# A change to a kernel

A Trainium2 kernel in raw Bass. Each change is traced through the code before it is run; then its result is given, and at the end why.

## The inputs

From the reference program:

~~~python
D_MODEL = 1024
BATCH = 1
SEQ = 1024
DEPTH = 1
CHUNK = 64
MIX_WIDTH = D_MODEL
LRU_WIDTH = MIX_WIDTH // 2
LRU_HEADS = 8
LRU_HEAD_DIM = LRU_WIDTH // LRU_HEADS
CONV_WIDTH = 4
LRU_C = 8.0
ATTN_WIDTH = MIX_WIDTH - LRU_WIDTH
FOX_HEADS = 8
FOX_HEAD_DIM = ATTN_WIDTH // FOX_HEADS
Q_BLOCK = 128
IN_COLS = 2 * LRU_WIDTH + 3 * ATTN_WIDTH + FOX_HEADS
PEER_HEADS = 8
PEER_NKEYS = 128
PEER_N_EXPERTS = PEER_NKEYS * PEER_NKEYS
PEER_QDIM = 256
PEER_HALF = PEER_QDIM // 2
PEER_TOPK = 16
PEER_TOKEN_BLOCK = 128
RMS_EPS = 1e-6
kernel_name = 'hymba_rglru_fox_peer_block'
_drawn_inputs = setup_inputs
def setup_inputs(seed: int = 0) -> dict:
    key = jax.random.key(seed)
    ks = jax.random.split(key, 24)
    f32 = jnp.float32
    def nrm(k, shape, scale):
        return jax.random.normal(k, shape, f32) * scale
    a0 = jax.random.uniform(ks[9], (DEPTH, LRU_WIDTH), f32, 0.9, 0.999)
    return {
        'x': nrm(ks[0], (BATCH, SEQ, D_MODEL), 1.0),
        'norm1_g': 1.0 + nrm(ks[1], (DEPTH, D_MODEL), 0.01),
        'w_in': nrm(ks[2], (DEPTH, D_MODEL, IN_COLS), D_MODEL ** -0.5),
        'conv_w': nrm(ks[3], (DEPTH, CONV_WIDTH, LRU_WIDTH), CONV_WIDTH ** -0.5),
        'conv_b': nrm(ks[4], (DEPTH, LRU_WIDTH), 0.01),
        'lru_wa': nrm(ks[5], (DEPTH, LRU_HEADS, LRU_HEAD_DIM, LRU_HEAD_DIM), LRU_HEAD_DIM ** -0.5),
        'lru_ba': nrm(ks[6], (DEPTH, LRU_WIDTH), 0.01),
        'lru_wx': nrm(ks[7], (DEPTH, LRU_HEADS, LRU_HEAD_DIM, LRU_HEAD_DIM), LRU_HEAD_DIM ** -0.5),
        'lru_bx': nrm(ks[8], (DEPTH, LRU_WIDTH), 0.01),
        'lru_lambda': jnp.log(a0) - jnp.log1p(-a0),
        'fox_bf': jax.random.uniform(ks[10], (DEPTH, FOX_HEADS), f32, 1.0, 4.0),
        'gn_lru_g': 1.0 + nrm(ks[11], (DEPTH, LRU_WIDTH), 0.01),
        'gn_fox_g': 1.0 + nrm(ks[12], (DEPTH, ATTN_WIDTH), 0.01),
        'w_out': nrm(ks[13], (DEPTH, MIX_WIDTH, D_MODEL), MIX_WIDTH ** -0.5),
        'norm2_g': 1.0 + nrm(ks[14], (DEPTH, D_MODEL), 0.01),
        'peer_wq': nrm(ks[15], (DEPTH, D_MODEL, PEER_HEADS * PEER_QDIM), D_MODEL ** -0.5),
        'peer_subkeys': nrm(ks[16], (DEPTH, PEER_HEADS, 2, PEER_NKEYS, PEER_HALF), PEER_HALF ** -0.5),
        'peer_u': nrm(ks[17], (DEPTH, PEER_N_EXPERTS, D_MODEL), D_MODEL ** -0.5),
        'peer_v': nrm(ks[18], (DEPTH, PEER_N_EXPERTS, D_MODEL), 0.25),
        'final_g': 1.0 + nrm(ks[19], (D_MODEL,), 0.01),
    }
def setup_inputs(seed=0):
    import zlib
    import numpy as np
    out = dict(_drawn_inputs(seed))
    spreads = {}
    factors = {'norm1_g': 3.656,
     'lru_ba': 33.072,
     'lru_bx': 31.805,
     'gn_lru_g': 40.191,
     'gn_fox_g': 41.646,
     'norm2_g': 37.623,
     'final_g': 32.132,
     'conv_b': 7.257}
    for name, (base, spread) in spreads.items():
        noise = np.random.default_rng([zlib.crc32(name.encode()), seed]).standard_normal(out[name].shape)
        drawn = base * np.exp(spread * noise) if base else spread * noise
        out[name] = __import__('jax').numpy.asarray(drawn.astype(out[name].dtype))
    for name, factor in factors.items():
        out[name] = (out[name] * factor).astype(out[name].dtype)
    return out
~~~

## The kernel

This version passes the check below. Parts that the changes do not touch are left out, as marked.

~~~python
from contextlib import ExitStack
import concourse.bass as bass
from concourse import mybir
ALU = mybir.AluOpType
ACT = mybir.ActivationFunctionType
AX_X = mybir.AxisListType.X
F32 = mybir.dt.float32
F32R = mybir.dt.float32r
BF16 = mybir.dt.bfloat16
U32 = mybir.dt.uint32
I32 = mybir.dt.int32
P = 128
# ... lines 13 to 23 left out
        self.engine, self.semaphore, self.count, self.base = engine, semaphore, 0, 0
# ... lines 25 to 53 left out
def split_high(act, nc, m, i):
    act.wait_ge(m.w_in[i % 2], 16 * (i // 2 + 1))
    nc.scalar.activation(m.w_hi[:, i % 2], m.w[:, i % 2], ACT.Copy).then_inc(m.w_hi_done, 1)
def three_terms(nc, m, to, i, half):
    KT = m.d.D // P
    cols = slice(half * HALF, (half + 1) * HALF)
    terms = [(w, part, k) for w, part in ((m.w_hi, 0), (m.w_hi, 1), (m.w_lo, 0)) for k in range(KT)]
# ... lines 61 to 63 left out
def project(nc, d, m, sem):
    D, S, G = d.D, d.S, d.GROUP
    KT, NT, CT = D // P, S // P, G // P
    HD = d.LHD
    CHUNKS = 2 * CT
    X_RING = 4
    with ExitStack() as own_memory:
        sb = lambda n, s, t=F32: own_memory.enter_context(nc.sbuf_tensor(n, s, t))
# ... lines 72 to 75 left out
        wf = sb("w_forget", [P, KT, d.FH])
        wf_hi, wf_lo = sb("w_forget_hi", [P, KT, d.FH], F32R), sb("w_forget_lo", [P, KT, d.FH], F32R)
# ... lines 78 to 80 left out
        turned = ps("turned1", [P, 2, KT, P])
# ... lines 82 to 93 left out
        with nc.Block() as block:
# ... lines 95 to 131 left out
            def _(act):
                A = nc.scalar.activation
                def high(b):
                    act.wait_ge(turned_done, b + 1)
                    A(m.hh[:, 0, :, b * P:(b + 1) * P], turned[:, b % 2], ACT.Copy).then_inc(high_done, 1)
                for b in range(NT):
# ... lines 138 to 143 left out
                    if b:
                        high(b - 1)
                    if b in (2, 3):
                        split_high(act, nc, m, b - 2)
                high(NT - 1)
                act.wait_ge(small_in, 32)
                A(wf_hi[:], wf[:], ACT.Copy).then_inc(forget_hi, 1)
                for n, (i, half) in enumerate(items):
                    act.wait_ge(product_done, n + 1)
                    g, c = divmod(i, CT)
                    to, func, pad = (m.xrT, ACT.Copy, d.PAD) if g == 0 else (m.gateT, ACT.Gelu_apprx_tanh, 0)
# ... lines 155 to 165 left out
            def _(dve):
                v = nc.vector
                own = Done(dve, dve1)
                def low(b):
                    dve.wait_ge(high_done, b + 1)
                    cols = slice(b * P, (b + 1) * P)
                    v.tensor_tensor(m.hh[:, 1, :, cols], turned[:, b % 2], m.hh[:, 0, :, cols].bitcast(F32), ALU.subtract
                                    ).then_inc(low_done, 1)
                def split_low(i):
                    dve.wait_ge(m.w_hi_done, i + 1)
                    v.tensor_tensor(m.w_lo[:, i % 2], m.w[:, i % 2], m.w_hi[:, i % 2].bitcast(F32), ALU.subtract
# ... lines 177 to 179 left out
                for b in range(NT):
# ... lines 181 to 188 left out
                    if b:
                        low(b - 1)
                    if b in (3, 4):
                        split_low(b - 3)
                low(NT - 1)
                dve.wait_ge(forget_hi, 1)
                v.tensor_tensor(wf_lo[:], wf[:], wf_hi[:].bitcast(F32), ALU.subtract).then_inc(forget_lo, 1)
# ... lines 196 to 198 left out
            def _(pe):
                def turn(b):
# ... lines 201 to 203 left out
                    for k in range(KT):
# ... lines 205 to 224 left out
                for half in range(2):
# ... lines 226 to 228 left out
                    terms = [(w, part, k) for w, part in ((wf_hi, 0), (wf_hi, 1), (wf_lo, 0)) for k in range(KT)]
# ... lines 230 to 233 left out
def recur(nc, d, m, sem):
    S, CT, NT, KT, FH, HD = d.S, d.GROUP // P, d.S // P, d.D // P, d.FH, d.FHD
# ... lines 236 to 239 left out
    with ExitStack() as own_memory:
        sb = lambda n, s, t=F32: own_memory.enter_context(nc.sbuf_tensor(n, s, t))
# ... lines 242 to 266 left out
        with nc.Block() as block:
# ... lines 268 to 273 left out
            def _(pool):
                pool.memset(m.values[:], 1.0).then_inc(ones_set, 1)
                for i in range(FIRST + 2, CHUNKS):
                    pool.wait_ge(m.w_hi_done, i + 1)
                    pool.tensor_tensor(m.w_lo[:, i % 2], m.w[:, i % 2], m.w_hi[:, i % 2].bitcast(F32), ALU.subtract
# ... lines 279 to 317 left out
            def _(act):
                own = Done(act, act2)
                A = nc.scalar.activation
                def evict(i, half):
# ... lines 322 to 326 left out
                    A(to, product[:, n % 4], ACT.Copy, scale=d.QSCALE if which == 0 else 1.0).then_inc(product_read, 1)
# ... lines 328 to 330 left out
                def keep_v(p):
# ... lines 332 to 334 left out
                    A(m.values[:, :, p, 0:HD], turned[:, :, 0:HD], ACT.Copy)
                    A(m.values[:, :, p, P:P + HD], turned[:, :, HD:P], ACT.Copy).then_inc(v_kept, 1)
# ... lines 337 to 378 left out
            def _(dve):
# ... lines 380 to 417 left out
                own.link(v.tensor_tensor(fs, fs, fa, ALU.subtract))
# ... lines 419 to 430 left out
def attend(nc, d, m, sem):
    S, CT, NT, FH, HD = d.S, d.GROUP // P, d.S // P, d.FH, d.FHD
# ... lines 433 to 439 left out
    LOGIT_BANKS, PROBS, SLOTS, HALF0 = 3, 6, 3, 4
# ... lines 441 to 447 left out
    with ExitStack() as own_memory:
        sb = lambda n, s, t=F32: own_memory.enter_context(nc.sbuf_tensor(n, s, t))
# ... lines 450 to 452 left out
        q_both, k_twice = sb("q_hi_and_lo", [P, SLOTS, S], F32R), sb("k_hi_twice", [P, SLOTS, S], F32R)
        q_more, k_more = sb("q_hi_and_rows", [P, SLOTS, S], F32R), sb("k_lo_and_rows", [P, SLOTS, S], F32R)
# ... lines 455 to 457 left out
        f_hi, f_lo = q_both[0:FH, SLOTS - 1], k_twice[0:FH, SLOTS - 1]
# ... lines 459 to 482 left out
        after = {0: [("lru", 0)], 1: [("lru", 1)], 2: [("lru", 2)], 3: [("fox", 0)], 4: [("lru", 3)],
                 5: [("fox", 1)], 6: [("fox", 2)]}
        with nc.Block() as block:
# ... lines 486 to 489 left out
            def _(pool):
# ... lines 491 to 516 left out
                def set_later_rows():
                    later_slots = slice(1, SLOTS)
# ... lines 519 to 522 left out
                def copy(h):
                    here, there = half_rows(h)
                    s = h % SLOTS
# ... lines 526 to 552 left out
            def _(pe):
# ... lines 554 to 569 left out
                def row_logits(h, i):
                    t, kh = PIECES[i]
                    s = h % SLOTS
# ... lines 573 to 592 left out
                def key_logits(h, i):
                    half, j = KEY_TILES[i]
                    n, s = ST * h + i, h % SLOTS
# ... lines 596 to 610 left out
                def weigh(h, i):
# ... lines 612 to 615 left out
                    if j == 0:
                        if h:
                            pe.wait_ge(fox_done, 2 * h - 1 + half)
                        else:
                            pe.wait_ge(f_kept, 2 * SLOTS)
# ... lines 621 to 650 left out
            def _(act):
                A = nc.scalar.activation
                def keep_forget(slots):
                    for half, cols in enumerate(halves(2)):
                        act.wait_ge(f_placed, half + 1)
                        for slot in slots:
                            A(k_more[F_ROWS, slot, cols], mixed[F_ROWS, half], ACT.Copy).then_inc(f_kept, 1)
                def high(h):
                    here, there = half_rows(h)
                    s, p = h % SLOTS, h // 2
                    if h >= SLOTS:
                        act.wait_ge(logitT_made, ST * (h - SLOTS + 1))
                    A(k_twice[here, s], m.k[here, p], ACT.Copy).then_inc(high_done, 1)
                    A(q_both[here, s], m.q[here, p], ACT.Copy).then_inc(high_done, 1)
# ... lines 665 to 679 left out
                high(0)
                act.wait_ge(rows_set, 3)
                keep_forget([0])
                high(1)
                act.wait_ge(masked, ROWS_LATER)
                keep_forget(range(1, SLOTS))
                high(2)
                read = []
                for h in range(FH):
                    for i in range(ST):
                        exp(h, i)
                        if i == 2 and h >= 1 and h + 2 < FH:
                            high(h + 2)
# ... lines 693 to 695 left out
                        if h == FH - 2 and i == 1:
                            act.wait_ge(sums_made, 1)
                            act.wait_ge(masked, ROWS_LATER + 1)
                            A(m.square_sums[:, 0, :, 0], sums[:, 0:NT], ACT.Copy).then_inc(sums_read, 1)
                square("fox", PAIRS - 1)
                act.wait_ge(sums_made, 3)
                A(m.square_sums[:, 1].rearrange("p t a -> p a t"),
                  sums[:, NT:3 * NT].rearrange("p (a t) -> p a t", a=2), ACT.Copy).then_inc(sums_read, 1)
            @block.vector
            def _(dve):
                v = nc.vector
                def low(h):
                    here, there = half_rows(h)
                    s, p = h % SLOTS, h // 2
                    dve.wait_ge(high_done, 2 * h + 2)
                    if h >= SLOTS:
                        dve.wait_ge(logitT_made, ST * (h - SLOTS + 1))
                    v.tensor_tensor(k_more[0:HD, s], m.k[here, p], k_twice[here, s].bitcast(F32), ALU.subtract
                                    ).then_inc(low_done, 1)
                    v.tensor_tensor(q_both[there, s], m.q[here, p], q_both[here, s].bitcast(F32), ALU.subtract
                                    ).then_inc(low_done, 1)
# ... lines 717 to 730 left out
                def split_tops(h):
# ... lines 732 to 740 left out
                    v.tensor_tensor(lo, raw[:, h % 2, 0:NT], hi, ALU.subtract).then_inc(tops_done, 1)
                def place_tops(h):
# ... lines 743 to 745 left out
                    v.scalar_tensor_tensor(
                        out=q_more[MAX_ROWS, h % SLOTS].rearrange("p (t n) -> p t n", n=P),
# ... lines 748 to 763 left out
                v.tensor_tensor(f_lo[:], m.forget[:], f_hi[:].bitcast(F32), ALU.subtract).then_inc(f_split, 1)
# ... lines 765 to 768 left out
                low(0)
# ... lines 770 to 776 left out
                low(1)
                low(2)
                for h in range(FH):
# ... lines 780 to 789 left out
                    if h >= 1 and h + 2 < FH:
                        low(h + 2)
# ... lines 792 to 796 left out
def mix_out(nc, d, m, sem):
    D, S, G = d.D, d.S, d.GROUP
    NT, CT, KT = S // P, G // P, D // P
    with ExitStack() as own_memory:
        sb = lambda n, s, t=F32: own_memory.enter_context(nc.sbuf_tensor(n, s, t))
# ... lines 802 to 804 left out
        x2 = sb("x2_row", [P, 2, D])
# ... lines 806 to 812 left out
        turned = ps("turned_h2", [P, 2, KT, P])
# ... lines 814 to 827 left out
        with nc.Block() as block:
            @block.gpsimd
            def _(pool):
                for n in range(2):
                    pool.wait_ge(m.wq_in[n], 16)
                    pool.tensor_copy(m.wq_hi[:, n], m.wq[:, n]).then_inc(m.wq_hi_done, 1)
                    pool.wait_ge(m.wq_hi_done, n + 1)
                    pool.tensor_tensor(m.wq_lo[:, n], m.wq[:, n], m.wq_hi[:, n].bitcast(F32), ALU.subtract
                                       ).then_inc(m.wq_lo_done, 1)
            @block.sync
            def _(sp):
                for b in range(NT):
# ... lines 840 to 844 left out
                    if b in (2, 3):
                        sp.dma_start(m.wq[:, b - 2], d.peer_wq[:, (b - 2) * P:(b - 1) * P].rearrange("(k p) n -> p k n", p=P)
                                     ).then_inc(m.wq_in[b - 2], 16)
                    if b >= 2:
                        sp.dma_start(d.x2[(b - 2) * P:(b - 1) * P, :], x2[:, b % 2]).then_inc(x2_stored[b % 2], 16)
                for b in (NT - 2, NT - 1):
                    sp.wait_ge(dve4, added(b, X2))
                    sp.dma_start(d.x2[b * P:(b + 1) * P, :], x2[:, b % 2]).then_inc(x2_stored[b % 2], 16)
# ... lines 853 to 855 left out
            def _(act):
# ... lines 857 to 859 left out
                for b in range(NT):
# ... lines 861 to 863 left out
                    A(squares[:], x2[:, b % 2], ACT.Square, accum_out=ssq[:, b:b + 1]).then_inc(squared, 1)
# ... lines 865 to 867 left out
                    A(columns(0, b), turned[:, b % 2], ACT.Copy).then_inc(h2_hi, 1)
            @block.vector
            def _(dve):
# ... lines 871 to 878 left out
                def add_groups(b):
# ... lines 880 to 884 left out
                    own.link(v.scalar_tensor_tensor(out=x2[:, s], in0=out_lru[:].rearrange("p a b -> p (a b)"),
# ... lines 886 to 889 left out
                    own.link(v.scalar_tensor_tensor(out=x2[:, s], in0=out_fox[:].rearrange("p a b -> p (a b)"),
                                                    scalar=rgroup[:, 1, b:b + 1], in1=x2[:, s],
                                                    op0=ALU.mult, op1=ALU.add))
                def normalize(b):
# ... lines 894 to 901 left out
                    own.link(v.scalar_tensor_tensor(out=h2_of(b), in0=x2[:, s], scalar=r2[:, b:b + 1],
                                                    in1=gain2[:], op0=ALU.mult, op1=ALU.mult))
                    assert own.count == normalizing(b) + ROWS
                def low(b):
                    dve.wait_ge(h2_hi, b + 1)
                    own.link(v.tensor_tensor(columns(1, b), turned[:, b % 2], columns(0, b).bitcast(F32), ALU.subtract))
                add_groups(0)
                add_groups(1)
                for b in range(NT):
                    normalize(b)
                    low(b)
# ... lines 913 to 916 left out
            def _(pe):
# ... lines 918 to 928 left out
                def turn(b):
                    pe.wait_ge(dve4, normalizing(b) + ROWS)
                    for k in range(KT):
# ... lines 932 to 1027 left out
def decode_heads(v, own, m, g, heads, place, line, part):
# ... lines 1029 to 1042 left out
    own.link(v.scalar_tensor_tensor(out=part, in0=place, scalar=float(STAIR_STARTS[-1]), in1=line,
                                    op0=ALU.subtract, op1=ALU.mult))
    own.mark(v.tensor_tensor(row, row, part, ALU.add))
    own.link(v.tensor_tensor(col, col, part, ALU.add))
    own.link(v.tensor_tensor(col, place, col, ALU.subtract))
# ... lines 1048 to 1059 left out
def score(nc, d, m, sem):
    D, S, NK, PH = d.D, d.S, d.NK, d.PH
    KT, NT, HP, F = D // P, S // P, 2 * d.PH, m.ROWS_TILES
    FROM = F * P
    DENSE = (S - FROM) // 2
    PIECES = [(0, FROM), (FROM, FROM + DENSE), (FROM + DENSE, S)]
    ITEMS = [(n, 0) for n in range(HP)] + [(n, piece) for n in range(HP) for piece in (1, 2)]
    BANKS = 3
    items_through = lambda s: s + 1 if s < HP else HP + 2 * (s - HP + 1)
    tiles_of = lambda s: range(F) if s < HP else range(F, NT)
    with ExitStack() as own_memory:
        sb = lambda n, s, t=F32: own_memory.enter_context(nc.sbuf_tensor(n, s, t))
        ps = lambda n, s: own_memory.enter_context(nc.psum_tensor(n, s, F32))
        keys = sb("subkey_rows", [P, HP, P])
        keysT = sb("subkeysT", [P, HP, P])
        w, whi, wlo = m.wq, m.wq_hi, m.wq_lo
# ... lines 1076 to 1084 left out
        score_ps = ps("score_ps", [P, 2, NT, NK])
# ... lines 1086 to 1089 left out
        hi_done, lo_done = m.wq_hi_done, m.wq_lo_done
        query_done, query_read = sem("query_done"), sem("query_read")
        scored, scores_read = sem("scored"), sem("scores_read")
        picked, step, rows_known = sem("heads_picked"), sem("rows_step"), sem("rows_known")
        gathered_through = lambda h: gathered.steps * (h + 1)
        dense_through = lambda h: gathered.steps * PH + m.dense.steps * (h + 1)
        with nc.Block() as block:
            @block.sync
            def _(sp):
                sp.dma_start(keys[:], d.peer_subkeys.rearrange("h n c -> n h c")).then_inc(keys_in, 16)
                for s in range(2, 2 * HP):
                    sp.wait_ge(lo_done, s - 1)
# ... lines 1102 to 1113 stand in the diff
                own, rows = Done(dve, picked), Done(dve, step)
                rows.mark(v.tensor_copy(places[:], m.iota[:, 0:TOP]))
                for h in range(PH):
                    dve.wait_ge(scores_read, 2 * h + 2)
                    for _part in pick_head(v, own, m, gathered, h):
                        pass
                own.wait(own.count)
                rows.mark(v.tensor_copy(m.top_idxf[:, :, gathered.tiles], gathered.idx[:]))
                decode_heads(v, rows, m, gathered, slice(0, PH), decode[:, 0], decode[:, 1], decode[:, 2])
                for f in range(F):
                    for n in range(6):
                        rows.link(key_part(v, m, f, n, expert, hot[:], places[:]))
                    v.scalar_tensor_tensor(out=m.row_of[:, f], in0=expert[:, 0].rearrange("p h k -> p (h k)"),
                                           scalar=float(NK), in1=expert[:, 1].rearrange("p h k -> p (h k)"),
                                           op0=ALU.mult, op1=ALU.add).then_inc(rows_known, 1)
                    dve.wait_ge(rows_known, f + 1)
                for h in range(m.EARLY):
                    dve.wait_ge(scores_read, HP + 2 * h + 2)
# ... lines 1132 to 1135 left out
            def _(pe):
                def query_of(j):
                    n, piece = ITEMS[j]
                    start, stop = PIECES[piece]
                    s = n if piece == 0 else HP + n
                    if piece < 2:
                        pe.wait_ge(lo_done, s + 1)
                    if j >= BANKS:
                        pe.wait_ge(query_read, j - BANKS + 1)
                    for i, (part, t) in enumerate([(whi, 0), (whi, 1), (wlo, 0)]):
                        for k in range(KT):
                            last = nc.tensor.matmul(query[:, j % BANKS, 0:stop - start], part[:, s % 2, k],
                                                    m.h2_of_rows[:, t, k] if piece == 0 else
                                                    m.h2T[:, t, k, start - FROM:stop - FROM],
                                                    start=i == 0 and k == 0, stop=i == 2 and k == KT - 1)
                    last.then_inc(query_done, 1)
                def score_of(s):
                    pe.wait_ge(query_read, items_through(s))
                    if s >= 2:
                        pe.wait_ge(scores_read, s - 1)
                    for t in tiles_of(s):
                        last = nc.tensor.matmul(score_ps[:, s % 2, t], qT[:, s % 2, t * P:(t + 1) * P],
                                                keysT[:, s % HP], start=True, stop=True)
                    last.then_inc(scored, 1)
                def turn_keys():
                    pe.wait_ge(keys_in, 16)
                    for g in range(HP // 4):
# ... lines 1163 to 1167 left out
                    pe.wait_ge(keysT_done, HP // 4)
                for n in range(HP):
# ... lines 1170 to 1174 left out
                for n in range(HP):
                    query_of(HP + 2 * n)
                    score_of(HP + n - 1)
                    query_of(HP + 2 * n + 1)
                score_of(2 * HP - 1)
            @block.scalar
            def _(act):
                A = nc.scalar.activation
                def query_out(j):
                    n, piece = ITEMS[j]
                    start, stop = PIECES[piece]
                    s = n if piece == 0 else HP + n
                    act.wait_ge(query_done, j + 1)
                    if n >= 2 and piece < 2:
                        act.wait_ge(scored, s - 1)
                    A(qT[:, n % 2, start:stop], query[:, j % BANKS, 0:stop - start], ACT.Copy).then_inc(query_read, 1)
                def split_high(s):
                    act.wait_ge(w_in[s % 2], 16 * (s // 2 + 1))
                    act.wait_ge(query_done, items_through(s - 2))
                    A(whi[:, s % 2], w[:, s % 2], ACT.Copy).then_inc(hi_done, 1)
                def scores_out(s):
                    h, p = s % HP // 2, s % 2
                    act.wait_ge(scored, s + 1)
                    if s < HP:
# ... lines 1199 to 1208 left out
                    A(to[:, h % ring, p], score_ps[:, s % 2, tiles.start:tiles.stop], ACT.Copy).then_inc(scores_read, 1)
                for n in range(HP):
                    query_out(n)
                    if n == 0:
                        for g in range(HP // 4):
                            act.wait_ge(keys_turned, g + 1)
                            A(keysT[:, 4 * g:4 * g + 4, :], keys_ps[:], ACT.Copy).then_inc(keysT_done, 1)
                    else:
                        scores_out(n - 1)
                    split_high(n + 2)
                for n in range(HP):
                    query_out(HP + 2 * n)
                    scores_out(HP + n - 1)
# ... lines 1222 to 1228 stand in the diff
    DENSE = S - F * P
    HALVES = [slice(h * DENSE // 2, (h + 1) * DENSE // 2) for h in range(2)]
    WIDTH = DENSE // 2
    GROUP, SLOTS, PART = 4, 4, 8
    GROUPS = P // GROUP
    ALL = (NT - F) * GROUPS
    DOTS = F * P
    ROWS = DOTS + m.V_FIRST
    RING = 6
    QUARTERS = 4 * NK
# ... lines 1239 to 1245 stand in the diff
    groups_at = lambda q: range(paced(q, ALL, SPREAD_FROM, SPREAD_TO), paced(q + 1, ALL, SPREAD_FROM, SPREAD_TO))
    hots_at = lambda q: groups_at(q + 5)
    rows_by = lambda q: (EARLY_DOTS * q // KEYS_FROM if q < KEYS_FROM else
                         EARLY_DOTS + paced(q, ROWS - EARLY_DOTS, KEYS_FROM, ROWS_TO))
    rows_at = lambda q: range(rows_by(q), rows_by(q + 1))
    fetches_at = lambda q: range(rows_by(q + 6) if q else 0, rows_by(q + 7))
    gates_at = lambda q: groups_at(q + 4)
    early = [F]
# ... lines 1254 to 1257 left out
    order = sorted(range(F, NT), key=lambda t: keys_from[t])
    apart = {t: 1 if t in early else APART for t in range(F, NT)}
    assert all(keys_from[b] - keys_from[a] >= (KEY_STEPS + 1) * apart[a] for a, b in zip(order, order[1:]))
    nth = {t: order.index(t) for t in range(F, NT)}
    dense_nth = {t: t - F for t in range(F, NT)}
    stepping_at = lambda q, n: [t for t in order if keys_from[t] + n * apart[t] == q]
    tiles_at = lambda q, after: [t for t in order if keys_from[t] + (KEY_STEPS - 1) * (apart[t] - 1) + after == q]
    dots_end = {f: min(q for q in range(QUARTERS + 1) if rows_by(q) >= P * (f + 1)) for f in range(F)}
# ... lines 1266 to 1274 stand in the diff
        second_lo = sb("second_hot_lo", [P, SLOTS, GROUP, NK], F32R)
        spread = m.pick_memory[:, 0:2 * NK * 32].rearrange("p (b e t) -> p b e t", b=2, t=32)
        hot = m.pick_memory[:, 2 * NK * 32:2 * NK * 32 + PH * TOP * TOP // 2].bitcast(BF16).rearrange(
            "p (k r) -> p k r", r=TOP)
        places = sb("places", [P, TOP], BF16)
        route = sb("route", [P, 2, 3, PH, TOP])
        gsum = sb("gate_sums", [P, PH, NT])
        routeT = sb("routeT", [P, 2, 3, P])
        gate_hi, gate_lo = sb("gateT_hi", [P, 2, P], F32R), sb("gateT_lo", [P, 2, P])
        rows = sb("u_rows", [P, RING, D])
        dots = m.row_weight
        WIDE = PH * (NT - F) * TOP
        decode_wide = [m.pick_memory[:, i * WIDE:(i + 1) * WIDE].rearrange("p (h n) -> p h n", h=PH) for i in range(3)]
        below_top = m.pick_memory[:, 3 * WIDE:3 * WIDE + PH * NT * TOP].rearrange("p (h t k) -> p h t k", h=PH, k=TOP)
# ... lines 1289 to 1296 stand in the diff
        spread_done, spread_read = sem("spread_done"), sem("spread_read")
        spread_stored = [sem("spread_stored0"), sem("spread_stored1")]
        picked = sem("late_heads_picked")
        gating, shifted, exp_done = sem("gate_step"), sem("pairs_shifted"), sem("pairs_exp")
        key_step, route_turned, routeT_done = sem("key_step"), sem("route_turned"), sem("routeT_done")
        fetched = [sem(f"u_row_in{b}") for b in range(RING)]
        row_used, dots_read, weighted = sem("u_or_v_row_used"), sem("dots_read"), sem("row_weights_done")
        keys = m.iota[:].rearrange("p (a n) -> p a n", a=1).to_broadcast([P, GROUP, NK])
        each = lambda values: values.rearrange("p (t a) -> p t a", a=1).to_broadcast([P, GROUP, NK])
        def wait_low(engine, c):
            if c < POOL_LOWS:
                engine.wait_ge(ulo_pool, c + 1)
            else:
                engine.wait_ge(ulo_dve, c - POOL_LOWS + 1)
        with nc.Block() as block:
            @block.sync
            def _(sp):
# ... lines 1314 to 1321 stand in the diff
                        load(c + U_RING)
                    sp.wait_ge(act_done, 2 * c + 2)
                    sp.dma_start(d.acts[c], act_out[:, c % 2]).then_inc(act_stored[c % 2], 16)
                    for q in range(4 * c, 4 * c + 4):
                        for g in groups_at(q):
                            if (g + 1) % PART == 0:
                                part = g // PART
                                sp.wait_ge(spread_read, g + 1)
                                sp.dma_start(d.gates[part].rearrange("p e t -> p (e t)"),
                                             spread[:, part % 2].rearrange("p e t -> p (e t)")
                                             ).then_inc(spread_stored[part % 2], 16)
                    if c == 1:
                        sp.dma_start(m.y_first[:], d.x2[0:P, :]).then_inc(y_first_in, 16)
                for b in range(2):
                    sp.wait_ge(spread_stored[b], 16 * (ALL // PART // 2))
                for x in range(DOWN_LOADS):
                    load_down(sp, d, m, x)
            @block.tensor
            def _(pe):
                def spread_out(g):
# ... lines 1342 to 1344 left out
                    for j in range(GROUP):
                        nc.tensor.matmul(spread_ps[:, g % 2, j], first_hot[:, g % SLOTS, j],
                                         second_hi[:, g % SLOTS, j], start=True, stop=False)
                        last = nc.tensor.matmul(spread_ps[:, g % 2, j], first_hot[:, g % SLOTS, j],
                                                second_lo[:, g % SLOTS, j], start=False, stop=True)
                    last.then_inc(spread_done, 1)
                terms = [(part, t, k) for part, t in ((uhi, 0), (uhi, 1), (ulo, 0)) for k in range(KT)]
# ... lines 1352 to 1373 left out
                    for g in groups_at(q):
                        spread_out(g)
                    for t in tiles_at(q, TURN_AFTER):
                        if t >= F:
                            turn_route(t)
            @block.scalar
            def _(act):
                A = nc.scalar.activation
                def high(c):
# ... lines 1383 to 1389 stand in the diff
                    if col == 0 and part >= 2:
                        act.wait_ge(spread_stored[part % 2], 16 * (part // 2))
                    A(spread[:, part % 2, :, col * GROUP:(col + 1) * GROUP].rearrange("p e t -> p t e"),
                      spread_ps[:, g % 2], ACT.Copy).then_inc(spread_read, 1)
                def gelu(c, half):
                    act.wait_ge(pre_done, 2 * c + half + 1)
                    if half == 0 and c >= 2:
# ... lines 1397 to 1403 stand in the diff
                    for j in range(GROUP):
                        A(second_lo[:, g % SLOTS, j], second_hi[:, g % SLOTS, j].bitcast(F32), ACT.Identity,
                          scale=gate_lo[:, t % 2, first + j:first + j + 1])
                    for j in range(GROUP):
                        last = A(second_hi[:, g % SLOTS, j], second_hi[:, g % SLOTS, j].bitcast(F32), ACT.Identity,
                                 scale=gate_hi[:, t % 2, first + j:first + j + 1].bitcast(F32))
                    last.then_inc(gates_hot, 1)
                for q in range(QUARTERS):
                    c = q // 4
                    if q % 4 == 0 and c + 1 < NK:
                        high(c + 1)
# ... lines 1415 to 1420 left out
                    if q == KEYS_FROM - 2:
                        act.wait_ge(shifted, 1)
                        A(m.pair_val[:], below_top, ACT.Exp).then_inc(exp_done, 1)
                    for f in range(F):
                        if q == min(dots_end[f] + 2, QUARTERS - 1):
                            act.wait_ge(row_used, P * (f + 1))
                            A(dots[:, f], dots[:, f], ACT.Gelu_apprx_tanh).then_inc(dots_read, 1)
            @block.gpsimd
# ... lines 1429 to 1435 stand in the diff
                    if k >= RING:
                        pool.wait_ge(row_used, k - RING + 1)
                    if f == F:
                        f, table = 0, d.peer_v
                    else:
# ... lines 1441 to 1447 stand in the diff
                        low(c + 1)
                    for k in fetches_at(q):
                        fetch(k)
            @block.vector
            def _(dve):
                v = nc.vector
                own = Done(dve, picked)
                iota = places[:]
# ... lines 1456 to 1483 left out
                v.tensor_tensor(below_top, gates[:], gates[:, :, :, 0:1].to_broadcast([P, PH, NT, TOP]), ALU.subtract
# ... lines 1485 to 1506 left out
                def keep(t, n):
# ... lines 1508 to 1511 left out
                            dve.wait_ge(spread_done, (i - 1) * GROUPS)
                        v.tensor_copy(routeT[:, i % 2], route_ps[:]).then_inc(routeT_done, 1)
                    elif n == 1:
                        dve.wait_ge(routeT_done, 3 * i + 1)
                        v.tensor_copy(gate_hi[:, i % 2], routeT[:, i % 2, 2]).then_inc(routeT_done, 1)
                    else:
                        dve.wait_ge(routeT_done, 3 * i + 2)
                        v.tensor_tensor(gate_lo[:, i % 2], routeT[:, i % 2, 2], gate_hi[:, i % 2].bitcast(F32),
# ... lines 1520 to 1526 stand in the diff
                    tokens = slice(first, first + GROUP)
                    if first == 0:
                        dve.wait_ge(routeT_done, 3 * i + 3)
                    if g >= SLOTS:
                        dve.wait_ge(spread_done, g - SLOTS + 1)
                    v.tensor_tensor(first_hot[:, g % SLOTS], keys, each(routeT[:, i % 2, 0, tokens]), ALU.is_equal)
                    v.tensor_tensor(second_hi[:, g % SLOTS], keys, each(routeT[:, i % 2, 1, tokens]), ALU.is_equal
                                    ).then_inc(hot_done, 1)
                for q in range(KEYS_FROM, QUARTERS + 4):
                    c = q // 4
                    if q % 4 == 1 and POOL_LOWS <= c + 1 < NK:
                        low(c + 1)
# ... lines 1539 to 1563 left out
DOWN_C, DOWN_PART, V_RING, W_RING, DOWN_LOADS = 4, 32, 3, 4, 3
def load_down(sp, d, m, x):
    n, c = divmod(x, DOWN_C)
    v_rows = d.peer_v.rearrange("(p e) n -> p e n", p=d.NK)
# ... lines 1568 to 1572 left out
    sp.wait_ge(m.act_stored[x % 2], 16 * (x // 2 + 1))
# ... lines 1574 to 1579 left out
def experts_down(nc, d, m, sem):
    D, S, NK = d.D, d.S, d.NK
    NT, F = S // P, m.ROWS_TILES
    DENSE = S - F * P
    C, PART = DOWN_C, DOWN_PART
    NG = NK // C
# ... lines 1586 to 1592 left out
    before = lambda k: [i + 1 for i in range(k) if ROWS[i][0] == ROWS[k][0]][-1:]
    order = lambda n: KEPT + TURNING if n == 0 else list(range(BANKS))
# ... lines 1595 to 1601 left out
    with ExitStack() as own_memory:
        sb = lambda n, s, t=F32: own_memory.enter_context(nc.sbuf_tensor(n, s, t))
        prod, gate, vt = m.prod, m.gate, m.vt
        whi, wlo = sb("w_hi", [P, 2, C, DENSE], F32R), sb("w_lo", [P, 2, C, DENSE], F32R)
# ... lines 1606 to 1610 left out
        y_in = sem("x2_in")
# ... lines 1612 to 1625 left out
            if b < F:
                engine.wait_ge(row_added, AXPYS)
            elif 2 * (b - F) < len(KEPT):
                engine.wait_ge(kept_read, 2 * (b - F) + 2)
            else:
                engine.wait_ge(out_read, len(TURNING) * (NG - 1) + 2 * (b - F) + 2 - len(KEPT))
        with nc.Block() as block:
            @block.sync
            def _(sp):
                sp.dma_start(gain[:], d.final_g.partition_broadcast(P)).then_inc(m.gains_in, 16)
                for x in range(DOWN_LOADS, NK):
                    load_down(sp, d, m, x)
                for i, b in enumerate(SCALED):
                    sp.wait_ge(scaled, i + 1)
                    sp.dma_start(d.out[b * P:(b + 1) * P, :], m.y_of(b)).then_inc(stored, 16)
                sp.wait_ge(stored, 16 * NT)
            @block.gpsimd
            def _(pool):
                def fetch(k):
                    f, slot = ROWS[k]
                    if k >= ROW_RING:
                        pool.wait_ge(row_added, k - ROW_RING + 1)
                    pool.indirect_dma_start(rows[:, k % ROW_RING], None, d.peer_v, bass.IndirectOffsetOnAxis(
                        ap=m.row_of[:, f, slot:slot + 1], axis=0)).then_inc(fetched[k % ROW_RING], 16)
                asked = lambda x: min(ROW_RING + max(x - C, 0) * AXPYS // (NK - 2 * C), AXPYS)
                for k in range(asked(0)):
                    fetch(k)
                for x in range(NK):
                    pool.wait_ge(vhi_done, x + 1)
                    for k in range(asked(x), asked(x + 1)):
                        fetch(k)
                for k in range(asked(NK), AXPYS):
                    fetch(k)
            @block.scalar
            def _(act):
                act.dma_start(m.y_rest[:, 0:F - 1], d.x2[P:F * P].rearrange("(t p) n -> p t n", p=P)).then_inc(y_in, 16)
                act.dma_start(m.y_rest[:, F - 1:], d.x2[F * P:].rearrange("(t p) n -> p t n", p=P)).then_inc(y_in, 16)
                for x in range(NK):
                    n, c = divmod(x, C)
                    if c == 0 and n >= 2:
                        act.wait_ge(out_done, BANKS * (n - 1))
                    act.wait_ge(v_in[x % V_RING], 16 * (x // V_RING + 1))
                    nc.scalar.activation(vhi[:, n % 2, c], vt[:, x % V_RING], ACT.Copy).then_inc(vhi_done, 1)
                    act.wait_ge(prod_done, x + 1)
                    nc.scalar.activation(whi[:, n % 2, c], prod[:, x % W_RING], ACT.Copy).then_inc(whi_done, 1)
                act.wait_ge(wlo_done, NK)
                for e, batch in enumerate(BATCHES):
                    for b in batch:
                        wait_tile(act, b)
# ... lines 1675 to 1683 left out
            def _(dve):
# ... lines 1685 to 1692 left out
                def low(x):
                    n, c = divmod(x, C)
                    dve.wait_ge(whi_done, x + 1)
                    if c == 0 and n >= 2:
                        dve.wait_ge(out_done, BANKS * (n - 1))
                    v.tensor_tensor(wlo[:, n % 2, c], prod[:, x % W_RING], whi[:, n % 2, c].bitcast(F32), ALU.subtract
                                    ).then_inc(wlo_done, 1)
                def low_of_v(x):
                    n, c = divmod(x, C)
                    dve.wait_ge(vhi_done, x + 1)
                    v.tensor_tensor(vlo[:, n % 2, c], vt[:, x % V_RING], vhi[:, n % 2, c].bitcast(F32), ALU.subtract
# ... lines 1704 to 1719 left out
                for x in range(C):
                    low_of_v(x)
                    multiply(x)
                    low(x)
                dve.wait_ge(y_in, 32)
# ... lines 1725 to 1740 left out
                for n in range(NG):
                    for i, j in enumerate(order(n)):
                        for x in range(C):
                            if n + 1 < NG and i == x * BANKS // C:
                                multiply(C * (n + 1) + x)
                            if n + 1 < NG and i == x * BANKS // C + 1:
                                low(C * (n + 1) + x)
# ... lines 1748 to 1757 left out
            def _(pe):
                def multiply(n, j, chunks):
# ... lines 1760 to 1763 left out
                    for c in chunks:
                        for k, (a, e) in enumerate(((whi, vhi), (whi, vlo), (wlo, vhi))):
# ... lines 1766 to 1782 left out
def hybrid_block(nc, args, stop=None):
# ... lines 1784 to 1789 left out
    d.peer_u_turned = args["peer_u_turned"]
    d.out = args["out"]
    d.S, d.D = d.x.shape
# ... lines 1793 to 1796 left out
    d.PH, d.NK, d.TOP = d.peer_subkeys.shape[0] // 2, d.peer_subkeys.shape[1], 16
    NT, CT, KT = d.S // P, d.GROUP // P, d.D // P
    scratch = lambda n, s: nc.dram_tensor(n, s, F32, kind="Internal").ap()
    d.x2 = scratch("x2_dram", [d.S, d.D])
    F = 3
    dense = d.S - F * P
    d.acts = scratch("acts_dram", [d.NK, d.NK, dense])
    d.gates = scratch("gates_dram", [dense // 32, d.NK, d.NK, 32])
    with ExitStack() as memory:
        def sem(name):
            return memory.enter_context(nc.semaphore(name))
        m = Parts()
        m.d, m.ROWS_TILES, m.EARLY = d, F, 2
        sb = lambda stack, n, s, t=F32, **k: stack.enter_context(nc.sbuf_tensor(n, s, t, **k))
# ... lines 1811 to 1823 left out
        with ExitStack() as groups:
# ... lines 1825 to 1833 left out
            m.forget = sb(heads, "forget", [d.FH, d.S], side="right")
            with ExitStack() as early:
                m.hh = sb(early, "hT_hi_lo", [P, 2, KT, d.S], F32R)
                m.w = sb(early, "w_in_columns", [P, 2, KT, P])
                m.w_hi, m.w_lo = sb(early, "w_in_hi", [P, 2, KT, P], F32R), sb(early, "w_in_lo", [P, 2, KT, P], F32R)
# ... lines 1839 to 1844 left out
                m.q = sb(heads, "qT", [P, CT, d.S], side="right")
                m.k = sb(heads, "kT", [P, CT, d.S], side="right")
                m.values = sb(heads, "values_and_ones", [P, NT, CT, P + d.FHD], side="right")
                recur(nc, d, m, sem)
                if stop == "recur": return m
            m.w_out = sb(groups, "w_out_sb", [P, KT, d.D])
            with heads:
                attend(nc, d, m, sem)
            if stop == "attend": return m
# ... lines 1854 to 1865 stand in the diff
        state = lambda n, s, t=F32: sb(picks, n, s, t)
        picks = ExitStack()
        m.row_of = sb(memory, "row_numbers", [P, F, P], U32)
        m.row_weight = sb(memory, "row_weights", [P, F, P])
        m.V_FIRST = 48
        m.y_first = sb(memory, "y_first", [P, d.D])
        m.pick_memory = sb(memory, "pick_memory", [P, 10752])
        DENSE_LOADS = W_RING * dense
        m.prod = m.pick_memory[:, 0:DENSE_LOADS].rearrange("p (a t) -> p a t", a=W_RING)
# ... lines 1875 to 1877 left out
        m.act_stored = [sem("act_stored0"), sem("act_stored1")]
# ... lines 1879 to 1895 left out
        def pick_pieces(piece, ring, tiles):
            scores = piece(ring, 2, tiles, d.NK).rearrange("p (a b t n) -> p a b t n", a=ring, b=2, n=d.NK)
            rest = piece(2, tiles, d.NK).rearrange("p (b t n) -> p b t n", b=2, n=d.NK)
# ... lines 1899 to 1905 left out
        in_gathered = pick_pieces(pieces(m.DENSE_APART * 2 * DT * d.NK), m.GATHERED_RING, F)
# ... lines 1907 to 1912 left out
        with h2, picks:
            with h2_rows_part:
# ... lines 1915 to 1918 left out
        m.y_rest = sb(memory, "y_rest", [P, NT - 1, d.D])
        m.y_of = lambda b: m.y_rest[:, b - 1] if b else m.y_first[:]
# ... lines 1921 to 1923 left out
def kernel(**inputs):
# ... lines 1925 to 1929 left out
    for name in _INS:
# ... lines 1931 to 1935 left out
        if name == "peer_u":
# ... lines 1937 to 1939 left out
            args["peer_u_turned"] = nc.dram_tensor("in_peer_u_turned", turned.shape, mybir.dt.from_np(turned.dtype),
                                                   kind="ExternalInput").ap()
        arrays[f"in_{name}"] = a
        args[name] = nc.dram_tensor(f"in_{name}", a.shape, mybir.dt.from_np(a.dtype), kind="ExternalInput").ap()
    shape = inputs["x"].shape
    args["out"] = nc.dram_tensor("out_rows", shape[1:], F32, kind="ExternalOutput").ap()
# ... lines 1946 to 1948 left out
~~~

## The check

Each version is built for the chip and then run in the instruction-level simulator with its race detector on. The run must end, and the outputs must be finite and agree with the reference within bounds. A version can fail by a data race, a semaphore race, a deadlock, NaN or inf, wrong values, a read of memory that it has not written, or a refusal by the build. The simulator fills memory that was never written with NaN and refuses most reads of bytes that still belong to an earlier tile.

## Change 1, to the kernel above

~~~diff
--- before.py
+++ after.py
@@ -1102,12 +1102,17 @@
                     n = s % HP
                     sp.dma_start(w[:, s % 2], d.peer_wq[:, n * P:(n + 1) * P].rearrange("(k p) n -> p k n", p=P)
                                  ).then_inc(w_in[s % 2], 16)
+                for c in range(2):
+                    sp.wait_ge(lo_done, 2 * HP - 1 + c)
+                    sp.dma_start(w[:, c], d.peer_u_turned[c]).then_inc(m.u_in[c], 16)
             @block.gpsimd
             def _(pool):
                 for s in range(2, 2 * HP):
                     pool.wait_ge(hi_done, s + 1)
                     pool.tensor_tensor(wlo[:, s % 2], w[:, s % 2], whi[:, s % 2].bitcast(F32), ALU.subtract
                                        ).then_inc(lo_done, 1)
+                pool.wait_ge(m.uhi_done, 1)
+                pool.tensor_tensor(wlo[:, 0], w[:, 0], whi[:, 0].bitcast(F32), ALU.subtract).then_inc(m.ulo_pool, 1)
             @block.vector
             def _(dve):
                 v = nc.vector
@@ -1222,7 +1227,11 @@
                     query_out(HP + 2 * n + 1)
                     if n + 2 < HP:
                         split_high(HP + n + 2)
+                act.wait_ge(m.u_in[0], 16)
+                act.wait_ge(query_done, items_through(2 * HP - 2))
+                A(whi[:, 0], w[:, 0], ACT.Copy).then_inc(m.uhi_done, 1)
                 scores_out(2 * HP - 1)
+U_RING = 3
 def experts_up(nc, d, m, sem):
     D, S, NK, PH = d.D, d.S, d.NK, d.PH
     KT, NT, F = D // P, S // P, m.ROWS_TILES
@@ -1239,7 +1248,7 @@
     POOL_LOWS = 32
     KEYS_FROM, SPREAD_FROM, SPREAD_TO = 120, 144, QUARTERS - 16
     EARLY_DOTS, ROWS_TO = 48, QUARTERS - 4
-    LEAD, U_RING = SLOTS - 1, 3
+    LEAD = SLOTS - 1
     KEY_STEPS, TURN_AFTER = 7, 12
     def paced(q, total, first, stop):
         return min(max((q - first) * total // (stop - first), 0), total)
@@ -1266,9 +1275,9 @@
     with ExitStack() as own_memory:
         sb = lambda n, s, t=F32: own_memory.enter_context(nc.sbuf_tensor(n, s, t))
         ps = lambda n, s: own_memory.enter_context(nc.psum_tensor(n, s, F32))
-        u = sb("u_chunk", [P, U_RING, KT, P])
-        uhi = sb("uT_hi", [P, 2, KT, P], F32R)
-        ulo = sb("uT_lo", [P, 2, KT, P], F32R)
+        u_third = sb("u_third", [P, KT, P])
+        u = [m.wq[:, 0], m.wq[:, 1], u_third[:]]
+        uhi, ulo = m.wq_hi, m.wq_lo
         act_out = sb("expert_acts", [P, 2, DENSE])
         first_hot = sb("first_hot", [P, SLOTS, GROUP, NK], F32R)
         second_hi = sb("second_hot_hi", [P, SLOTS, GROUP, NK], F32R)
@@ -1289,8 +1298,7 @@
         pre = ps("expert_pre", [P, 4, HALF])
         spread_ps = ps("spread_ps", [P, 2, GROUP, NK])
         route_ps = ps("route_ps", [P, 3, P])
-        u_in = [sem(f"u_in{b}") for b in range(U_RING)]
-        uhi_done, ulo_pool, ulo_dve = sem("u_hi_done"), sem("u_lo_by_pool"), sem("u_lo_by_dve")
+        u_in, uhi_done, ulo_pool, ulo_dve = m.u_in, m.uhi_done, m.ulo_pool, sem("u_lo_by_dve")
         pre_done, act_done = sem("pre_done"), sem("expert_act_done")
         act_stored, y_first_in = m.act_stored, sem("y_first_in")
         hot_done, gates_hot = sem("hot_done"), sem("gates_hot")
@@ -1314,8 +1322,8 @@
                 def load(c):
                     if c >= U_RING:
                         wait_low(sp, c - U_RING)
-                    sp.dma_start(u[:, c % U_RING], d.peer_u_turned[c]).then_inc(u_in[c % U_RING], 16)
-                for c in range(U_RING):
+                    sp.dma_start(u[c % U_RING], d.peer_u_turned[c]).then_inc(u_in[c % U_RING], 16)
+                for c in range(2, U_RING):
                     load(c)
                 for c in range(NK):
                     if c + U_RING < NK:
@@ -1383,7 +1391,7 @@
                     act.wait_ge(u_in[c % U_RING], 16 * (c // U_RING + 1))
                     if c >= 2:
                         act.wait_ge(pre_done, 2 * c - 2)
-                    A(uhi[:, c % 2], u[:, c % U_RING], ACT.Copy).then_inc(uhi_done, 1)
+                    A(uhi[:, c % 2], u[c % U_RING], ACT.Copy).then_inc(uhi_done, 1)
                 def spread_out(g):
                     part, col = divmod(g, PART)
                     act.wait_ge(spread_done, g + 1)
@@ -1397,7 +1405,6 @@
                         act.wait_ge(act_stored[c % 2], 16 * (c // 2))
                     A(act_out[:, c % 2, half * WIDTH:(half + 1) * WIDTH], pre[:, (2 * c + half) % 4, 0:WIDTH],
                       ACT.Gelu_apprx_tanh).then_inc(act_done, 1)
-                high(0)
                 def gate(g):
                     t, first = g // GROUPS, g % GROUPS * GROUP
                     act.wait_ge(hot_done, g + 1)
@@ -1429,7 +1436,7 @@
             def _(pool):
                 def low(c):
                     pool.wait_ge(uhi_done, c + 1)
-                    pool.tensor_tensor(ulo[:, c % 2], u[:, c % U_RING], uhi[:, c % 2].bitcast(F32), ALU.subtract
+                    pool.tensor_tensor(ulo[:, c % 2], u[c % U_RING], uhi[:, c % 2].bitcast(F32), ALU.subtract
                                        ).then_inc(ulo_pool, 1)
                 def fetch(k):
                     f, slot = divmod(k, P)
@@ -1441,7 +1448,6 @@
                         table = d.peer_u
                     pool.indirect_dma_start(rows[:, k % RING], None, table, bass.IndirectOffsetOnAxis(
                         ap=m.row_of[:, f, slot:slot + 1], axis=0)).then_inc(fetched[k % RING], 16)
-                low(0)
                 for q in range(QUARTERS):
                     c = q // 4
                     if q % 4 == 1 and c + 1 < POOL_LOWS:
@@ -1520,7 +1526,7 @@
                                         ALU.subtract).then_inc(routeT_done, 1)
                 def low(c):
                     dve.wait_ge(uhi_done, c + 1)
-                    v.tensor_tensor(ulo[:, c % 2], u[:, c % U_RING], uhi[:, c % 2].bitcast(F32), ALU.subtract
+                    v.tensor_tensor(ulo[:, c % 2], u[c % U_RING], uhi[:, c % 2].bitcast(F32), ALU.subtract
                                     ).then_inc(ulo_dve, 1)
                 def hot_group(g):
                     i, first = g // GROUPS, g % GROUPS * GROUP
@@ -1854,12 +1860,14 @@
             h2 = ExitStack()
             m.h2T = sb(h2, "h2T", [P, 2, KT, dense], F32R, side="right")
             m.h2_kept = sb(h2, "h2_rows_kept", [P, F, d.D], side="right")
+            m.wq = sb(h2, "wq_then_u", [P, 2, KT, P], side="right")
+            m.wq_hi = sb(h2, "wq_then_uT_hi", [P, 2, KT, P], F32R, side="right")
+            m.wq_lo = sb(h2, "wq_then_uT_lo", [P, 2, KT, P], F32R, side="right")
             h2_rows_part = ExitStack()
             m.h2_of_rows = sb(h2_rows_part, "h2T_of_row_tiles", [P, 2, KT, F * P], F32R, side="right")
-            m.wq = sb(h2_rows_part, "wq_tile", [P, 2, KT, P], side="right")
-            m.wq_hi = sb(h2_rows_part, "wq_hi", [P, 2, KT, P], F32R, side="right")
-            m.wq_lo = sb(h2_rows_part, "wq_lo", [P, 2, KT, P], F32R, side="right")
             m.wq_in = [sem("wq_in0"), sem("wq_in1")]
+            m.u_in = [sem(f"u_in{b}") for b in range(U_RING)]
+            m.uhi_done, m.ulo_pool = sem("u_hi_done"), sem("u_lo_by_pool")
             m.wq_hi_done, m.wq_lo_done = sem("wq_hi_done"), sem("wq_lo_done")
             mix_out(nc, d, m, sem)
         if stop == "mix": return m
~~~

### Trace

1. Hunks in order.
 - `score`, sync: two new DMAs of `d.peer_u_turned[c]` into `w[:, c]`, adding to `m.u_in[c]`, after waits on `lo_done`.
 - `score`, pool: one new subtract into `wlo[:, 0]` after `uhi_done` 1, adding to `ulo_pool`.
 - `score`, scalar: a copy `w[:, 0]` to `whi[:, 0]` after `u_in[0]` and `query_done`, before the last `scores_out`.
 - `U_RING = 3` moves to module level.
 - `experts_up`: `u` becomes a list of `m.wq[:, 0]`, `m.wq[:, 1]`, `u_third[:]`; `uhi, ulo` become `m.wq_hi, m.wq_lo`; three semaphore names come from `m`.
 - Sync loads only c=2 up front; `high(0)` and the pool's `low(0)` go; indexing becomes `u[c % U_RING]`.
 - `hybrid_block`: `wq`, `wq_hi`, `wq_lo` move from `h2_rows_part` to `h2`, before `h2_of_rows`; the semaphores are created there.

2. Does the first new DMA overwrite a live weight tile? HP is 16, so score indexes run 0..31. `mix_out` adds 2 to `wq_lo_done` and the pool adds one for each s in 2..31, giving 32. For c=0 the wait is `2 * HP - 1` = 31, the lo of s=30. That is the last user of `w[:, 0]`. Its hi copy came earlier, because the pool waits `hi_done >= s + 1`. For c=1 the wait is 32, the lo of s=31, last user of `w[:, 1]`. Both overwrites follow all readers. The PE reads `whi` and `wlo`, never `w`.

3. Is `whi[:, 0]` free when the scalar engine writes it? `items_through(30)` = 16 + 2*(30-16+1) = 46. Items 44 and 45 are n=14, pieces 1 and 2, which is s=30. All matmuls reading `whi[:, 0]` and `wlo[:, 0]` have finished at 46. Items 46 and 47 use slot `s % 2` = 1. The engine's preceding `query_out(47)` has already waited for 48, so the new wait holds at once. The pool's read of `whi[:, 0]` in lo(30) precedes `lo_done` 31, then the DMA, then `u_in[0]` 16, which the scalar engine awaits.

4. Is 16 on `u_in[0]` the full landing? One DMA has added to it, and the Trainium skill's DMA page states that the full 16 means all data has landed. The second DMA adds to `u_in[1]`, so the two in-flight loads do not share a count.

5. The pool's subtract: it waits `uhi_done` 1, added only by the new copy. Thus `w[:, 0]` has landed, `whi[:, 0]` is written, and `wlo[:, 0]` has been released by `query_done` 46. Its neighbour lo(31) writes slot 1. Each core works on its own 16 partitions, so no other core's output is read. Operands are all SBUF and of the same kinds as in the loop above, so GpSimd's PSUM ban is not touched.

6. Could the new scalar wait close a cycle? It needs `u_in[0]`, then `lo_done` 31, then `hi_done` 31, from `split_high(30)` issued at n=12 in the second loop. Sync's earlier waits need lower `lo_done` counts only. PE's `score_of(31)` needs `query_read` 48, which `query_out(47)` added before the new wait. DVE's last pick in `score` needs `scores_out(19)`, which comes before the new wait. Nothing feeding `u_in[0]` needs `scores_out(31)`: the pool's lo and sync do not wait on `scores_read`. No cycle exists.

7. First trips in `experts_up`. Scalar at q=0 runs `high(1)`: `c % U_RING` = 1, wait `u_in[1] >= 16`, supplied by the second DMA whichever side of the block boundary it lands. It writes `whi[:, 1]` with no `pre_done` wait as c < 2. Are matmuls of s=31 still reading slot 1? `query_out(47)` on this same engine waited for `query_done` 48, covering them. The pool's lo(31) reads of `whi[:, 1]` and `w[:, 1]` precede `lo_done` 32, hence this DMA and this wait. Pool `low(1)` at q=1 waits `uhi_done` 2, so `wlo[:, 1]` is released through the same chain.

8. Removed calls: `high(0)` carried a wait on `u_in[0] >= 16` and one `uhi_done` increment; `low(0)` carried `uhi_done >= 1` and one `ulo_pool` increment. Each stands in `score` once. Next counts: `high(1)` makes `uhi_done` 2, `low(1)` makes `ulo_pool` 2, agreeing with `c + 1`. At c=31, the last pool low, `ulo_pool` is 32; at c=32 `wait_low` turns to `ulo_dve` 1. The semaphores are taken on `memory`, so they outlive `score`. The PE waits for chunks are left out.

9. Ring loads. Load(2) goes into `u_third`, new memory, with no wait, and adds to `u_in[2]`. At c=0 of the loop, load(3) waits `ulo_pool >= 1`, then writes `u[0]` = `m.wq[:, 0]`; `high(3)` waits 16*(3//3+1) = 32 on `u_in[0]`, which is 16 from `score` plus 16. Load(4) waits `ulo_pool` 2 and fills `m.wq[:, 1]`; `high(4)` waits 32. A middle trip c=60 waits 16*21 = 336 on `u_in[0]`: chunks 0,3..60 are 21 loads. The last chunk 127 is slot 1, needs 16*43 = 688, and chunks 1,4..127 are 43. Can a later increment meet an earlier wait? Load(c+3) follows low(c), which follows high(c)'s own wait, so no.

10. Could prior uses of `ulo` slots collide later? `high(2)` waits `pre_done` 2, both halves of chunk 0, before rewriting slot 0. `low(2)` follows it through `uhi_done` 3.

11. Names and shapes. `m.wq` is [P, 2, KT, P] in F32, so `m.wq[:, 0]` is [P, KT, P], equal to the old `u[:, i]`. `m.wq_hi` and `m.wq_lo` are [P, 2, KT, P] in F32R, equal to the old `uhi` and `ulo`. `u_third[:]` is [P, KT, P]. `U_RING` is global before `hybrid_block` runs, and the local assignment in `experts_up` is gone, so no unbound local remains. `m.u_in` exists before `score` is called.

12. Lifetime and space. With the right-hand stack, `h2_of_rows` is now topmost, and `with h2_rows_part` inside `with h2, picks` closes it first, so release stays last-in first-out. `experts_up` needs `m.h2T`, hence `h2` is live there along with the three tiles. Through `mix_out` and `score` the same set is live as before. In `experts_up`, one [P, KT, P] slice is 8*128*4 = 4096 bytes. Before: 3+2+2 slices = 28672 bytes. After: 1 slice of `u_third` plus 6 in the `h2` tiles = 28672 bytes. No growth. The exact scopes of left-out lines 1915 to 1918 cannot be seen; the printed nesting supports this.

13. Do other in-flight accesses touch these tiles? `load_down` writes the `experts_down` inputs; printed `m.prod` lies in `pick_memory`, apart from `h2`. The pick pieces are also not `wq`. Closed on printed lines.

14. Values: chunk 0 gets hi = copy and lo = u minus hi, the same arithmetic as before, only earlier. Finding: no fault found. The riskiest access is `high(1)` writing `whi[:, 1]` across the phase boundary with no `pre_done` wait; `act.wait_ge(query_done, j + 1)` in `query_out(47)` and `sp.wait_ge(lo_done, 2 * HP - 1 + c)` close it. The forecast is that the version will pass.

Verdict before the run: it passes the check (chance of passing: 91 in 100).

### Result

The version failed with a data race.

~~~text
RaceCondition: Single-core race (core 0)
WRITE(y_rest) without proper synchronization with prior op READ(expert_acts) that updates act_stored0 to 1024, but this WRITE only waited on act_stored0 >= 1008. Both are SDMA packets (numbered per (queue, engine) ring, over the whole run, in the order their producers registered them): prior is packets on HWDGE queue of SP (qSPDynamicHW) engines 0,1,2,3,4,5,6,7,8,9,10,11,12,13,14,15 (#355 on engine 0); current is packets on HWDGE queue of Activation (qActDynamicHW) engines 0,1,2,3,4,5,6,7,8,9,10,11,12,13,14,15 (#1 on engine 0): different DMA queues, and nothing but a waited semaphore orders pa [cut]
Prior Instruction I-7635 :  SP DMACopy wait:S[expert_act_done]>=254 out=[dt.float32@acts_dram_set+10321920:[[640, 128], [1, 640]]] in=[dt.float32@expert_acts_set:[[1280, 128], [1, 640]]] queue=qSPDynamicHW mode=Copy oob_is_err=True cce_op=AluOpType.bypass single_packet=False ant_dge_precooked=True  update:S[act_stored0]+=16
Current Instruction I-24940 : ACT DMACopy out=[dt.float32@y_rest_set+2048:[[7168, 128], [1024, 5], [1, 1024]]] in=[dt.float32@x2_dram_set+393216:[[1024, 128], [131072, 5], [1, 1024]]] queue=qActDynamicHW mode=Copy oob_is_err=True cce_op=AluOpType.bypass single_packet=False ant_dge_precooked=True  update:S[x2_in]+=16
~~~

## Trying a fix

The prior read is the SP store of `act_out[:, 0]` for chunk 126: `act_done` 254, and its completion brings `act_stored0` to 64 * 16 = 1024. The current write is the Activation queue's second `y_rest` load. The 1008 matches `gelu(126)`, which waits `16 * (c // 2)`; nothing printed awaits the final store. The message is cut after its queue remark. Replacing the 28672 bytes of `u`, `uhi` and `ulo` by the 4096 of `u_third` lowers `expert_acts` by 24576 bytes; `y_rest` (28672) likely begins at or below it and now covers it. Both final stores, chunks 126 and 127, must land first. Waiting on the scalar engine serves both loads, and its later `whi` writes should `expert_acts` reach beyond `y_rest`.

~~~diff
--- before.py
+++ after.py
@@ -1665,4 +1665,6 @@
             @block.scalar
             def _(act):
+                for b in range(2):
+                    act.wait_ge(m.act_stored[b], 16 * (NK // 2))
                 act.dma_start(m.y_rest[:, 0:F - 1], d.x2[P:F * P].rearrange("(t p) n -> p t n", p=P)).then_inc(y_in, 16)
                 act.dma_start(m.y_rest[:, F - 1:], d.x2[F * P:].rearrange("(t p) n -> p t n", p=P)).then_inc(y_in, 16)
~~~

Each store semaphore receives 64 increments of 16, so both waits end at 1024, after the reads of both `act_out` slots. The stores depend on `gelu` calls issued before this block, so no cycle arises. No space is added. The remaining risk is another tile that moved down with `expert_acts` and meets a different `experts_down` tile; the printed lines show no other store from the moved tiles left unwaited. A pass is likely. Chance of passing: 86 in 100.

The patched version passed the check.

The pass confirms that waiting for both final counts clears the reported race; the patched version was not run on a chip. The patch cures the fault, giving up any overlap of the `y_rest` loads with the last stores. "nothing printed awaits the final store" is false: `load_down(126)` waits for 1024, but later, on SP. That `y_rest` begins at or below `expert_acts` was guessed from left-out lines; the need for the slot 1 wait was not tested alone.

## Why change 1 failed

The deciding rule, from the Trainium skill's DMA page, is that the full completion count shows that a transfer has landed. The load has to come only after the store's read of `expert_acts`, and the full count shows that too. Within one ring a later packet's write comes after an earlier packet's read, but the store and the load use different queues, so nothing but a waited semaphore orders them. Before the change the placement protected these lines: the old tiles filled as many bytes as `y_rest`, so `expert_acts` started at or past its end, provided that `y_rest` begins no higher than `u` did, which rests on left-out lines. A chip could store overwritten activations; whether its timing would let it was not run.

The trace in hindsight. Step 13 went wrong: "Do other in-flight accesses touch these tiles?" looked only at the moved tiles, not at what slid into the bytes they left. Step 12 added left and right sides into one 28672 and wrote "No growth". That total is right, but it hid that the left side of `experts_up` shrank, so the later tiles of its `own_memory` moved down. Step 14 then wrote "no fault found" and forecast a pass, both wrong, and named an access to `whi[:, 1]` as the riskiest.

The printed code showed the danger: `m.y_rest = sb(memory, "y_rest", [P, NT - 1, d.D])` is exactly the size of the old `u`, `uhi` and `ulo`. In the failing version its two loads open the scalar block without a wait. SP ends `experts_up` with waits on `spread_stored` but none for the final `act_stored` counts, and the first three `load_down` calls ask only 16 or 32. With X bytes of `picks` below the tiles of `experts_up`, `y_rest` reaches `expert_acts` only if X is below 24576; the size of `picks` is left out, so the printed lines could raise the suspicion but not settle it.

To carry over. When a change shrinks or moves tiles in a stack-allocated phase, recompute where the remaining tiles land on each side and which later tile reuses those bytes. For each access to a shifted tile that may still be in flight, find what orders it before the later tile's first write. For a DMA, a wait for its full completion count does it; where the DMA only reads the tile, so does a later DMA's write that moves each shared byte on the same ring as that read.
